# Spreading of the first norm's gain: the load moved to the Activation queue and the copy out of PSUM shared by two engines

A Trainium2 kernel in raw Bass, reviewed for correctness before it was run.

## The reference

~~~python
import jax, jax.numpy as jnp
from jax import lax
import numpy as np
D_MODEL = 1024
BATCH = 1
SEQ = 1024
DEPTH = 1
D_MIX = D_MODEL
D_CONV = D_MIX // 2
N_CONV_HEADS = 8
CONV_WIDTH = 31
D_POOL = D_MIX - D_CONV
POOL_WINDOWS = (2, 4, 8, 16)
N_POOL_GROUPS = len(POOL_WINDOWS)
POOL_GROUP_DIM = D_POOL // N_POOL_GROUPS
D_IN = 2 * D_CONV + D_POOL
D_FF = 2816
FFN_CONV_WIDTH = 3
EPS = 1e-6
kernel_name = "hybrid_conformer_pool_convffn_block"
def _rmsnorm(x, g):
    xf = x.astype(jnp.float32)
    y = xf * lax.rsqrt(jnp.mean(xf * xf, axis=-1, keepdims=True) + EPS)
    return (y * g.astype(jnp.float32)).astype(x.dtype)
def _layernorm(x, g, b):
    xf = x.astype(jnp.float32)
    mu = jnp.mean(xf, axis=-1, keepdims=True)
    xc = xf - mu
    var = jnp.mean(xc * xc, axis=-1, keepdims=True)
    y = xc * lax.rsqrt(var + EPS) * g.astype(jnp.float32) + b.astype(jnp.float32)
    return y.astype(x.dtype)
def _causal_dwconv(x, w, b):
    k, c = w.shape
    y = lax.conv_general_dilated(
        x, w[:, None, :].astype(x.dtype), window_strides=(1,),
        padding=((k - 1, 0),), dimension_numbers=("NWC", "WIO", "NWC"),
        feature_group_count=c)
    return y + b
def _conformer_conv_mixer(a_val, a_gate, conv_w, conv_b, ln_g, ln_b):
    h = a_val * jax.nn.sigmoid(a_gate)
    h = _causal_dwconv(h, conv_w, conv_b)
    h = _layernorm(h, ln_g, ln_b)
    return jax.nn.silu(h)
def _multiscale_pool_mixer(xb, pool_w, pool_scale):
    bsz, s, _ = xb.shape
    xg = xb.reshape(bsz, s, N_POOL_GROUPS, POOL_GROUP_DIM).astype(jnp.float32)
    cs = jnp.cumsum(xg, axis=1)
    pos = jnp.arange(1, s + 1, dtype=jnp.float32)
    outs = []
    for gi, w in enumerate(POOL_WINDOWS):
        c = cs[:, :, gi]
        lag = jnp.pad(c[:, : s - w], ((0, 0), (w, 0), (0, 0)))
        cnt = jnp.minimum(pos, float(w))[None, :, None]
        outs.append((c - lag) / cnt - xg[:, :, gi])
    d = jnp.stack(outs, axis=2).astype(xb.dtype)
    y = jnp.einsum("bsgc,gcd->bsgd", d, pool_w).reshape(bsz, s, D_POOL)
    return y * pool_scale
def setup_inputs(seed: int = 0) -> dict:
    key = jax.random.key(seed)
    ks = jax.random.split(key, 17)
    f32 = jnp.float32
    L = DEPTH
    def nrm(k, shape, scale):
        return jax.random.normal(k, shape, f32) * scale
    return {
        "x": jax.random.normal(ks[0], (BATCH, SEQ, D_MODEL), f32),
        "norm_mix_g": 1.0 + nrm(ks[1], (L, D_MODEL), 0.05),
        "w_in": nrm(ks[2], (L, D_MODEL, D_IN), D_MODEL ** -0.5),
        "conv_a_w": nrm(ks[3], (L, CONV_WIDTH, D_CONV), CONV_WIDTH ** -0.5),
        "conv_a_b": nrm(ks[4], (L, D_CONV), 0.02),
        "ln_a_g": 1.0 + nrm(ks[5], (L, D_CONV), 0.05),
        "ln_a_b": nrm(ks[6], (L, D_CONV), 0.02),
        "pool_w": nrm(ks[7], (L, N_POOL_GROUPS, POOL_GROUP_DIM, POOL_GROUP_DIM), POOL_GROUP_DIM ** -0.5),
        "pool_scale": 1.0 + nrm(ks[8], (L, D_POOL), 0.1),
        "w_out": nrm(ks[9], (L, D_MIX, D_MODEL), D_MIX ** -0.5),
        "norm_ffn_g": 1.0 + nrm(ks[10], (L, D_MODEL), 0.05),
        "w_up": nrm(ks[11], (L, D_MODEL, 2 * D_FF), D_MODEL ** -0.5),
        "conv_f_w": nrm(ks[12], (L, FFN_CONV_WIDTH, D_FF), FFN_CONV_WIDTH ** -0.5),
        "conv_f_b": nrm(ks[13], (L, D_FF), 0.02),
        "w_down": nrm(ks[14], (L, D_FF, D_MODEL), D_FF ** -0.5),
        "norm_final_g": 1.0 + nrm(ks[15], (D_MODEL,), 0.05),
    }
def reference(x, norm_mix_g, w_in, conv_a_w, conv_a_b, ln_a_g, ln_a_b, pool_w,
              pool_scale, w_out, norm_ffn_g, w_up, conv_f_w, conv_f_b, w_down,
              norm_final_g):
    for l in range(DEPTH):
        h = _rmsnorm(x, norm_mix_g[l])
        proj = h @ w_in[l]
        a_val, a_gate, b_in = jnp.split(proj, [D_CONV, 2 * D_CONV], axis=-1)
        ya = _conformer_conv_mixer(a_val, a_gate, conv_a_w[l], conv_a_b[l],
                                   ln_a_g[l], ln_a_b[l])
        yb = _multiscale_pool_mixer(b_in, pool_w[l], pool_scale[l])
        x = x + jnp.concatenate([ya, yb], axis=-1) @ w_out[l]
        h = _rmsnorm(x, norm_ffn_g[l])
        gate, val = jnp.split(h @ w_up[l], 2, axis=-1)
        gate = _causal_dwconv(gate, conv_f_w[l], conv_f_b[l])
        x = x + (jax.nn.silu(gate) * val) @ w_down[l]
    return _rmsnorm(x, norm_final_g)
_drawn_inputs = setup_inputs
def setup_inputs(seed=0):
    import zlib
    import numpy as np
    out = dict(_drawn_inputs(seed))
    spreads = {}
    factors = {'conv_a_b': 3.925, 'ln_a_b': 7.258, 'conv_f_b': 6.64}
    for name, (base, spread) in spreads.items():
        noise = np.random.default_rng([zlib.crc32(name.encode()), seed]).standard_normal(out[name].shape)
        drawn = base * np.exp(spread * noise) if base else spread * noise
        out[name] = __import__('jax').numpy.asarray(drawn.astype(out[name].dtype))
    for name, factor in factors.items():
        out[name] = (out[name] * factor).astype(out[name].dtype)
    return out
~~~

## The kernel before

This version passed the check below.

Parts that the change does not touch are left out, as marked.

~~~python
from contextlib import ExitStack
import concourse.bass as bass
from concourse import mybir
P = 128
BANK = 512
F32 = mybir.dt.float32
F32R = mybir.dt.float32r
ALU = mybir.AluOpType
ACT = mybir.ActivationFunctionType
def hybrid_block(nc, x, norm_mix_g, w_in, conv_a_w, conv_a_b, ln_a_g, ln_a_b, pool_w, pool_scale,
                 w_out, norm_ffn_g, w_up, conv_f_w, conv_f_b, w_down, norm_final_g, out):
    _, SEQ, D = x.shape
    DEPTH, TAPS, D_CONV = conv_a_w.shape
    GROUPS, GDIM = pool_w.shape[1:3]
    D_FF = w_down.shape[1]
    FTAPS = conv_f_w.shape[1]
    WINDOWS = (2, 4, 8, 16)
    EPS = 1e-6
    KT = D // P
    TT = SEQ // P
    HALF = SEQ // 2
    HT = TT // 2
    CT = D_CONV // P
    FT = D_FF // P
    CHUNKS = FT // 2
# ... lines 26 to 39 left out
    CONV_SLOT = 3
    SLOT, J = {}, {}
    SLOTS = {
# ... lines 43 to 51 left out
    PE_ORDER = [
# ... lines 53 to 64 left out
    J_CONST, J_GAIN = J["const",], J["gain",]
    J_T1, J_OUT, J_T2 = ([J[kind, m] for m in range(TT)] for kind in ("t1", "out", "t2"))
    J_IN = [J["in", n] for n in range(2 * CT + GROUPS)]
    J_POOL = [J["pool", n] for n in range(GROUPS)]
    J_LN, J_BACK = ([[J[kind, h, b] for b in range(2)] for h in range(2)] for kind in ("ln", "back"))
    FACTORS = 7
    REST = (T1, T2, T3, T4, B22)
    LAST = CHUNKS - 1
    BLOCKS = [("up", 0, B11), ("up", 1, B11), ("up", 0, B21), ("up", 1, B21)]
# ... lines 74 to 82 left out
    STREAM = [key for i in range(LAST) for key in mixed(i)]
# ... lines 84 to 94 left out
    BLOCK = {key: n for n, key in enumerate(BLOCKS)}
    FIRST_LO = 4
    RING_W = 6
    EARLY = RING_W + 2
# ... lines 99 to 116 left out
    IN_COLS = (0, D_CONV, W2, D_CONV + W2, 2 * D_CONV + W2, 2 * D_CONV)
    OUT_ROWS = (0, 2, 6, 4)
    U_OUT = len(IN_COLS)
    U_FFN = U_OUT + len(OUT_ROWS)
    W_SLOT = (0, 1, 2, 0, 1, 2, 0, 1, 2, 3)
    POOL_UNITS = 3
    def half_count(q, t):
        return 2 * t + q + 1 if q < 2 else 2 * q + t + 1
    with ExitStack() as ctx:
        def sb(name, shape, dt=F32):
            return ctx.enter_context(nc.sbuf_tensor(name, shape, dt))
        def sem(name):
            return ctx.enter_context(nc.semaphore(name))
        ROWS = TAPS + 4
        BIAS, LN_G, LN_B, SCALE = range(TAPS, ROWS)
        HEAD = (TAPS + 1) * CT
        FROWS = (FTAPS + 1) * FT
        REST_ROWS = FROWS + (ROWS - TAPS - 1) * CT
        RING = 8
        def shared(name, shape, dt):
            with nc.sbuf_tensor(name, shape, dt) as view:
                pass
            return view
        act_hi = sb("act_hi", [P, KT, SEQ], F32R)
        act_lo_f = shared("act_lo_f", [P, KT, SEQ], F32)
        act_lo = sb("act_lo", [P, KT, SEQ], F32R)
        with ExitStack() as mixer:
            def early(name, shape, dt=F32):
                return mixer.enter_context(nc.sbuf_tensor(name, shape, dt))
# ... lines 146 to 149 left out
            with nc.sbuf_tensor("pw_hi", [P, GROUPS, P], F32R) as pw_hi:
                with nc.sbuf_tensor("pw_lo", [P, GROUPS, P], F32R) as pw_lo:
                    pass
            gain = early("gain", [P, D])
            prod = early("prod", [P, RING, HALF])
            conv = early("conv", [P, 2, CT, HALF])
# ... lines 156 to 169 left out
        with nc.sbuf_tensor("last_hi", [P, SEQ], F32R) as last_hi:
            with nc.sbuf_tensor("unused", [P, SEQ], F32):
                with nc.sbuf_tensor("junk", [P, 2, SEQ], F32) as junk:
# ... lines 173 to 191 left out
        edge = sb("edge", [P, WINDOWS[-1]])
        gain_part = sb("gain_part", [P, KT])
        eps = sb("eps", [P, 1])
        warm = sb("warm", [P, 1])
        warm_end = sb("warm_end", [P, 1])
        IN, FFN, FINAL, LN = range(4)
# ... lines 198 to 218 left out
        def factor_raw(f, k):
            low, high = slice(0, HALF), slice(HALF, SEQ)
            return {B11: gate_raw(f)[:, low], T1: gate_raw(f)[:, low], T2: gate_raw(f)[:, low],
                    T3: value_raw(f)[:, low], B21: gate_raw(f)[:, high], T4: gate_raw(f)[:, high],
# ... lines 223 to 242 left out
            return s12_f[:, 0, :] if f == 0 else s12_f[:, 1, :] if f % 2 else a11_lo_f[:, :]
        def gv_bufs(f):
            if f % 2 == 0:
                return last_hi[:, :], even[:, :], even_f[:, :]
            return odd_hi[:, :], odd[:, :], odd_f[:, :]
        WHOLE = (FT - 2, FT - 1)
        def part_operand(k):
            low, high = slice(0, HALF), slice(HALF, SEQ)
            return {0: (a11_hi[:, :], a11_lo[:, :]), 1: (s12_hi[:, 1, :], s12[:, 1, :]),
                    2: (s34_hi[:, 0, :], s34[:, 0, :]), 3: (odd_hi[:, high], odd[:, high]),
                    4: (odd_hi[:, low], odd[:, low]), 5: (s12_hi[:, 0, :], s12[:, 0, :]),
                    6: (s34_hi[:, 1, :], s34[:, 1, :])}[k]
        PART_INTO = ((0, 0), (0, 1), (1, 1), (1, 0), (0, 0), (1, 1), (0, 1))
        PART_BEFORE = (4, 6, 5, 3, 0, 2, 1)
        slot = [ctx.enter_context(nc.psum_tensor(f"slot{s}", [P, 2 * BANK], F32)) for s in range(4)]
        def slot_of(n):
            return slot[SLOT[n]]
        consts_loaded = sem("consts_loaded")
        pool_w_loaded = sem("pool_w_loaded")
        gain_part_loaded = sem("gain_part_loaded")
        gain_made = sem("gain_made")
        gain_loaded = sem("gain_loaded")
        half_loaded = [sem(f"half_loaded{n}") for n in range(4)]
        x_loaded = [sem(f"x_loaded{m}") for m in range(TT)]
        raw_loaded = [sem(f"raw_loaded{b}") for b in range(2)]
        stored = [sem(f"stored{b}") for b in range(4)]
        ident_ready = sem("ident_ready")
        small_ready = sem("small_ready")
        pe_done = sem("pe_done")
        chan_ready = sem("chan_ready")
        hi_done = sem("hi_done")
        lo_done = sem("lo_done")
        lo_pool_done = sem("lo_pool_done")
        pw_done = sem("pw_done")
        squares_done = sem("squares_done")
        std_done = sem("std_done")
        rstd_done = sem("rstd_done")
        normed = sem("normed")
        act_hi_done = sem("act_hi_done")
        act_lo_done = sem("act_lo_done")
        gate_half_done = sem("gate_half_done")
        sig_half_done = sem("sig_half_done")
        u_half_done = sem("u_half_done")
# ... lines 286 to 363 left out
        POOL_TILES = (2, TT - 3)
        def out_count(m):
            return sum(k not in POOL_TILES for k in range(m + 1))
        HI_PIECES = [
# ... lines 368 to 372 left out
        LO_PIECES = [
# ... lines 374 to 378 left out
        HI_DONE = {piece: n + 1 for n, piece in enumerate(HI_PIECES)}
        LO_DONE = {piece: n + 1 for n, piece in enumerate(LO_PIECES)}
        JOINED = {(0, 0): 1, (0, 1): 1, (1, 0): 2, (1, 1): 2, (2, 0): 3, (2, 1): 3, (3, 0): 4, (3, 1): 4}
        LIGHT = {(0, 0): 5, (0, 1): 20, (1, 0): 11, (2, 0): 11, (1, 1): 12, (3, 0): 10, (2, 1): 14, (3, 1): 14}
        FIRST_TAPS = [(0, 0), (0, 1), (1, 0), (1, 1), (2, 0), (2, 1), (3, 0), (3, 1)]
        PRODUCTS = [
# ... lines 385 to 395 left out
        ADDS = [
# ... lines 397 to 412 left out
        WINDOW_STEPS = [sum(2 * (k + 1) for k in range(g, GROUPS)) for g in range(GROUPS)]
        read = {J_CONST: (chan_ready, 2), J_GAIN: (gain_made, 1)}
        def t1_low(m, parts=(0, 1)):
            return max(LO_DONE["t1", m, r] for r in parts) if m < HT else LO_DONE["t1", m]
# ... lines 417 to 425 left out
                read[J_BACK[h][b]] = (act_lo_done, max(LO_DONE["ya", h, 2 * b + c] for c in range(2)))
        for m in range(TT):
            read[J_OUT[m]] = (x1_done, m + 1)
            read[J_T2[m]] = (act_lo_done, LO_DONE["t2", m]) if m < HT else (a22_ready, m - HT + 1)
        def half_of(buf, columns, t):
            if columns:
                return buf.rearrange("p (k n) -> p k n", k=KT)[:, :, t * P:(t + 1) * P]
            return buf[:, t * D:(t + 1) * D]
        def whole(buf, columns):
            return buf.rearrange("p (k n) -> p k n", k=KT if columns else 2)
        U2, U3, V1, G1, V0 = range(5)
        def sum_count(f, n):
            early = {(1, U2): 5, (1, U3): 6, (0, V0): 7}
            return early[f, n] if (f, n) in early else 5 * f + n + 1
        def lo_count(n):
            return n - FIRST_LO + 1
        def tile_of(m):
            q = m - HT
            return q, slice(m * P, (m + 1) * P), slice(q * P, (q + 1) * P)
        def psum_half(n, b):
            return slot_of(n)[:, b * BANK:(b + 1) * BANK].rearrange("p (k n) -> p k n", k=HT)
        block = ctx.enter_context(nc.Block())
        @block.sync
        def _(sp):
            def load_x(m):
                sp.dma_start(x_sb[:, m, :], x_rows[:, m, :]).then_inc(x_loaded[m], 16)
            def load_gain(src):
                sp.dma_start(gain[:, :], src.broadcast_to([P, D])).then_inc(gain_loaded, 16)
            def load_unit(q):
                if q >= 2 + POOL_UNITS:
                    sp.wait_ge(lo_done, 2 * (q - 2 - POOL_UNITS) + 2)
                elif q >= 2:
                    sp.wait_ge(lo_pool_done, half_count(q - 2, 1))
                if q < U_OUT:
                    src = w_in_v[:, :, IN_COLS[q]:IN_COLS[q] + W2]
                else:
                    src = w_out_v[:, OUT_ROWS[q - U_OUT]:OUT_ROWS[q - U_OUT] + 2, :]
                sp.dma_start(whole(raw[:, q % 2, :], q < U_OUT), src).then_inc(raw_loaded[q % 2], 16)
            def load_half(q, t):
                at = IN_COLS[q] + t * P
                sp.dma_start(half_of(raw[:, q, :], True, t), w_in_v[:, :, at:at + P]).then_inc(half_loaded[2 * q + t], 16)
            def load_gate(f):
                if f > 1:
                    sp.wait_ge(block_lo, lo_count(BLOCK["up", 0 if f == 2 else f - 1, T4]))
                src = w_up_v[:, :, f * P:(f + 1) * P]
                sp.dma_start(gate_raw(f).rearrange("p (k n) -> p k n", k=KT), src)\
                  .then_inc(gate1_loaded if f == 1 else gate_loaded, 16)
            def load_value(f, a):
                if f > 1:
                    sp.wait_ge(block_lo, lo_count(BLOCK["up", 0 if f == 2 else f - 1, B22 if a else T3]))
                src = w_up_v[:, a * HT:(a + 1) * HT, D_FF + f * P:D_FF + (f + 1) * P]
                sp.dma_start(value_raw(f)[:, a * HALF:(a + 1) * HALF].rearrange("p (k n) -> p k n", k=HT), src)\
                  .then_inc((value1_loaded if f == 1 else value_loaded)[a], 16)
            def load_up(f):
                load_value(f, 0)
                load_gate(f)
                load_value(f, 1)
            def load_down(i, kk):
                if i == 0:
                    last_read = ("up", 1, B22 if kk else T4)
                else:
                    last_read = ("part", i - 1, 6 if kk else 5)
                sp.wait_ge(block_lo, lo_count(BLOCK[last_read]))
                sp.dma_start(raw[:, 1, kk * SEQ:(kk + 1) * SEQ], w_down_v[:, 2 * i + kk, :])\
                  .then_inc(down_loaded[kk], 16)
            sp.dma_start(gain_part[:, :], norm_mix_g.rearrange("a (p c) -> (a p) c", p=P)).then_inc(gain_part_loaded, 16)
            for m in range(HT):
                load_x(m)
            load_half(0, 0)
            load_half(1, 0)
            load_x(HT)
            load_x(HT + 1)
            load_half(0, 1)
            load_x(HT + 2)
            load_x(HT + 3)
            load_half(1, 1)
            def load_rows(dst, at, src):
                rows = src.rearrange("r (c p) -> (r c) p", p=P)
                n = rows.shape[0]
                sp.dma_start(dst[at:at + n, :], rows).then_inc(consts_loaded, 16)
                return at + n
            load_rows(head_rows, load_rows(head_rows, 0, conv_a_w[0]), conv_a_b)
            at = load_rows(rest_rows, load_rows(rest_rows, 0, conv_f_w[0]), conv_f_b)
            for v in (ln_a_g, ln_a_b, pool_scale):
                at = load_rows(rest_rows, at, v)
            sp.dma_start(pw_raw, pool_w_v).then_inc(pool_w_loaded, 16)
            for q in range(2, U_FFN):
                load_unit(q)
            sp.wait_ge(pe_done, J_POOL[-1] + 1)
            load_gain(norm_ffn_g)
            sp.wait_ge(lo_done, 2 * (U_FFN - POOL_UNITS) - 2)
            load_up(0)
            sp.wait_ge(lo_done, 2 * (U_FFN - POOL_UNITS))
            load_gate(1)
            load_value(1, 0)
            load_value(1, 1)
            for j in range(CT):
                for h in range(2):
                    sp.wait_ge(conv_done[h], JOINED[j, h])
                load_x(HT + j)
            load_up(2)
# ... lines 527 to 535 left out
            load_down(LAST, 1)
            sp.wait_ge(pe_done, J["up", FT - 1, B22] + 1)
            sp.dma_start(final_gain[:, :], norm_final_g.rearrange("(a d) -> a d", a=1).broadcast_to([P, D]))\
              .then_inc(final_gain_loaded, 16)
            for m in range(TT - 1):
                if m in POOL_TILES:
                    sp.wait_ge(pool_out_ready, POOL_TILES.index(m) + 1)
                else:
                    sp.wait_ge(out_ready, out_count(m))
                sp.dma_start(out_rows[:, m, :], raw[:, m % 4 // 2, (m % 2) * D:(m % 2 + 1) * D])\
                  .then_inc(stored[m % 4], 16)
            for c in range(2):
                sp.wait_ge(out_ready, out_count(TT - 2) + 1 + c)
                sp.dma_start(out_rows[:, TT - 1, c * BANK:(c + 1) * BANK],
                             raw[:, 1, D + c * BANK:D + (c + 1) * BANK]).then_inc(stored[3], 16)
            for b in range(4):
                sp.wait_ge(stored[b], 16 * (3 if b == 3 else 2))
        @block.gpsimd
        def _(pool):
# ... lines 555 to 606 left out
            def s4_begin(m):
                q, cols, pair = tile_of(m)
                pool.wait_ge(s2_sum, q + 1)
                nc.gpsimd.tensor_tensor(sums_f[:, q, S4, 1], act_hi[:, HT:KT, pair].bitcast(F32),
                                        sums_f[:, q, S2, 1], ALU.subtract).then_inc(s4_part, 1)
            def s4_complete(m):
                q, cols, pair = tile_of(m)
                pool.wait_ge(s4_part, q + 1)
                nc.gpsimd.tensor_tensor(sums_f[:, q, S4, 1], sums_f[:, q, S4, 1],
                                        act_lo[:, HT:KT, pair].bitcast(F32), ALU.add).then_inc(s4_sum, 1)
            def low(*key):
                n = BLOCK[key]
# ... lines 619 to 807 left out
        def _(act):
            def norm_std(row, m):
# ... lines 810 to 819 left out
                nc.scalar.activation(std[:, row, m:m + 1], sumsq[:, row, m:m + 1], ACT.Sqrt,
                                     bias=eps[:, 0:1], scale=1.0 / D).then_inc(std_done, 1)
            def transposed_hi(n, m, rows=slice(0, KT)):
                act.wait_ge(pe_done, n + 1)
                nc.scalar.activation(act_hi[:, rows, m * P:(m + 1) * P],
                                     slot_of(n)[:, :].rearrange("p (k n) -> p k n", k=KT)[:, rows, :],
                                     ACT.Copy).then_inc(act_hi_done, 1)
            def half_hi(q, t):
                s, columns = W_SLOT[q], q < U_OUT
                last_user = {(3, 0): J_IN[0], (3, 1): J_IN[2], (4, 0): J_IN[1], (4, 1): J_IN[3], (5, 0): J_IN[4], (5, 1): J_IN[6]}
                for b in range(2):
                    last_user |= {(6, b): J_IN[7], (7, b): J_IN[9], (8, b): J_IN[2 * CT + 3]}
                if q < 2:
                    act.wait_ge(half_loaded[2 * q + t], 16)
                else:
                    act.wait_ge(raw_loaded[q % 2], 16 * (q // 2))
                if (q, t) in last_user:
                    act.wait_ge(pe_done, last_user[q, t] + 1)
                elif q == U_FFN - 1:
                    act.wait_ge(act_lo_done, LO_DONE["diff", GROUPS - 1])
                nc.scalar.activation(half_of(w_hi[s][:, :], columns, t),
                                     half_of(raw[:, q % 2, :], columns, t), ACT.Copy).then_inc(hi_done, 1)
            act.wait_ge(small_ready, 1)
            nc.scalar.activation(warm[:, :], eps[:, :], ACT.Sqrt)
            def t1_hi(m):
                transposed_hi(J_T1[m], m)
            def t1_half_hi(m, r):
                transposed_hi(J_T1[m], m, slice(r * HT, (r + 1) * HT))
            def consts_out(b):
                consts = slot_of(J_CONST)
                if b == 0:
                    act.wait_ge(pe_done, J_CONST + 1)
                    nc.scalar.activation(chan_head[:, :], consts[:, 0:HEAD], ACT.Copy).then_inc(chan_ready, 1)
                else:
                    nc.scalar.activation(chan_rest[:, :], consts[:, BANK:BANK + REST_ROWS],
                                         ACT.Copy).then_inc(chan_ready, 1)
            def first_sigmoid():
                act.wait_ge(gate_half_done, 2)
                act.wait_ge(pe_done, J_T1[6] + 1)
                nc.scalar.activation(tmp[:, 0, 0:HALF], slot_of(J_IN[1])[:, 0:HALF], ACT.Sigmoid)\
                  .then_inc(sig_half_done, 1)
            def pool_w_hi():
                act.wait_ge(pool_w_loaded, 16)
                act.wait_ge(normed, TT)
                nc.scalar.activation(pw_hi[:, :, :], pw_raw, ACT.Copy).then_inc(pw_done, 1)
            def gate_sigmoid(j):
                n = J_IN[2 * j + 1]
# ... lines 867 to 869 left out
                a = HALF if j == 0 else 0
                nc.scalar.activation(tmp[:, j % 2, a:SEQ], slot_of(n)[:, a:SEQ], ACT.Sigmoid).then_inc(sig_done, 1)
            def pool_tokens(g):
                n = J_IN[2 * CT + GROUPS - 1 - g]
                act.wait_ge(pe_done, n + 1)
                a = HALF if g == 1 else 0
                nc.scalar.activation(tokens[:, g, a:SEQ], slot_of(n)[:, a:SEQ], ACT.Copy).then_inc(tokens_ready, 1)
            def pool_tokens_half():
                n = J_IN[2 * CT + 2]
                act.wait_ge(tokens_half_made, 1)
                nc.scalar.activation(tokens[:, 1, 0:HALF], slot_of(n)[:, 0:HALF], ACT.Copy)\
                  .then_inc(tokens_half_read, 1)
            def first_tap(j, h):
# ... lines 883 to 894 left out
            def product(j, h, s):
# ... lines 896 to 906 left out
                nc.scalar.activation(prod[:, (n - 1) % RING, a - h * HALF:HALF], u[:, j, a - s:(h + 1) * HALF - s],
                                     ACT.Copy, scale=chan_col(j, TAPS - 1 - s)).then_inc(product_done, 1)
            def products(j, h, first, end):
                for s in range(first, end):
# ... lines 911 to 916 left out
            def ln_z(h, i):
                a = h * HT
                act.wait_ge(ln_shift_done, 2 * h + i // 2 + 1)
                bank = slice((i % 2) * BANK, (i % 2 + 1) * BANK)
                nc.scalar.activation(conv[:, h, i, :], slot_of(J_LN[h][i // 2])[:, bank], ACT.Identity,
                                     bias=shift[:, a + i:a + i + 1],
                                     scale=rstd[:, LN, a + i:a + i + 1]).then_inc(z_done, 1)
            def ln_silu(h, j):
                n = J_BACK[h][j // 2]
                y = slot_of(n)[:, (j % 2) * BANK:(j % 2 + 1) * BANK]
                act.wait_ge(pe_done, n + 1)
                nc.scalar.activation(y, y, ACT.Silu, scale=chan_col(j, LN_G),
                                     bias=chan_col(j, LN_B)).then_inc(silu_done, 1)
                act.wait_ge(silu_done, h * CT + j + 1)
                nc.scalar.activation(act_hi[:, j, h * HALF:(h + 1) * HALF], y,
                                     ACT.Copy).then_inc(act_hi_done, 1)
            def diff_hi(n):
                g = GROUPS - 1 - n
                act.wait_ge(pe_done, J_IN[-1] + 1)
                act.wait_ge(d_step, 3 * (n + 1))
                nc.scalar.activation(act_hi[:, CT + g, :], tokens[:, g, :], ACT.Copy).then_inc(act_hi_done, 1)
            def pool_output(n):
                g = GROUPS - 1 - n
                act.wait_ge(pe_done, J_POOL[n] + 1)
                nc.scalar.activation(act_hi[:, CT + g, :], slot_of(J_POOL[n])[:, :], ACT.Copy,
                                     scale=chan_col(g, SCALE)).then_inc(act_hi_done, 1)
            def block_high(*key):
# ... lines 944 to 969 left out
                else:
                    act.wait_ge(pe_done, block_used(block_before(n)))
                nc.scalar.activation(block_at(n, 0), block_raw(n), ACT.Copy).then_inc(block_hi, 1)
            def a22_high(m):
                q, cols, pair = tile_of(m)
                act.wait_ge(pe_done, J_T2[m] + 1)
                nc.scalar.activation(act_lo_f[:, HT:KT, cols], psum_half(J_T2[m], 1), ACT.Copy)\
                  .then_inc(a22_copied, 1)
                nc.scalar.activation(act_hi[:, HT:KT, cols], psum_half(J_T2[m], 1), ACT.Copy)\
                  .then_inc(a22_hi_done, 1)
            def s1_high(m):
                q, cols, pair = tile_of(m)
                act.wait_ge(s1_sum, q + 1)
                nc.scalar.activation(act_hi[:, 0:HT, cols], act_lo_f[:, 0:HT, cols], ACT.Copy).then_inc(s1_hi_done, 1)
            def s2_high(m):
                q, cols, pair = tile_of(m)
                act.wait_ge(s2_sum, q + 1)
                nc.scalar.activation(sums[:, q, S2, 0], sums_f[:, q, S2, 1], ACT.Copy).then_inc(s2_hi_done, 1)
            def s3_high(m):
                q, cols, pair = tile_of(m)
                act.wait_ge(s3_sum, q + 1)
                nc.scalar.activation(sums[:, q, S3, 0], sums_f[:, q, S3, 1], ACT.Copy).then_inc(s3_hi_done, 1)
            def s4_high(m):
                q, cols, pair = tile_of(m)
                act.wait_ge(s4_sum, q + 1)
                nc.scalar.activation(sums[:, q, S4, 0], sums_f[:, q, S4, 1], ACT.Copy).then_inc(s4_hi_done, 1)
            def t2_std(m):
                act.wait_ge(x1_done, m + 1)
# ... lines 998 to 1000 left out
            def p1_copy(f):
                act.wait_ge(pe_done, J["up", f, B11] + 1)
                if f >= 2:
                    g = 0 if f == 2 else f - 1
                    act.wait_ge(sum_step, sum_count(g, V0))
                nc.scalar.activation(u2_buf(f), slot[gate_slot(f)][:, 0:BANK], ACT.Copy).then_inc(p1_copied, 1)
            def last_tap(f):
                act.wait_ge(pe_done, J["up", f, B21] + 1)
# ... lines 1009 to 1019 left out
            def gv_high(f):
                act.wait_ge(gated, f + 1)
                if f == FT - 2:
                    act.wait_ge(pe_done, J["up", FT - 1, B22] + 1)
                nc.scalar.activation(gv_bufs(f)[0], gv_bufs(f)[2], ACT.Copy).then_inc(gv_hi_done, 1)
            def a11_high(i):
                act.wait_ge(gated, 2 * i + 1)
                if i:
                    act.wait_ge(pe_done, J["part", i - 1, 0, 1] + 1)
                nc.scalar.activation(a11_hi[:, :], even_f[:, 0:HALF], ACT.Copy).then_inc(a11_hi_done, 1)
            def d3_high(i):
                act.wait_ge(d3_sum, i + 1)
                nc.scalar.activation(s34_hi[:, 0, :], s34_f[:, 0, :], ACT.Copy).then_inc(d3_hi_done, 1)
            def odd_high(i):
                act.wait_ge(gated, 2 * i + 2)
                nc.scalar.activation(odd_hi[:, :], odd_f[:, :], ACT.Copy).then_inc(odd_hi_done, 1)
            def d12_high(i):
                act.wait_ge(d2_sum, i + 1)
                if i == 0:
                    act.wait_ge(pe_done, J["up", 2, B11] + 1)
                nc.scalar.activation(s12_hi[:, :, :], s12_f[:, :, :], ACT.Copy).then_inc(d12_hi_done, 1)
            def d4_high(i):
                act.wait_ge(d4_sum, i + 1)
                nc.scalar.activation(s34_hi[:, 1, :], s34_f[:, 1, :], ACT.Copy).then_inc(d4_hi_done, 1)
            def high(f, k):
                block_high("up", f, k)
            def down_high(i, b):
                block_high("down", i, b)
            def t2_hi(m):
                transposed_hi(J_T2[m], m)
            norm_std(IN, 0)
            norm_std(IN, 1)
            norm_std(IN, 2)
            norm_std(IN, 3)
            t1_half_hi(0, 1)
            half_hi(0, 0)
            t1_half_hi(0, 0)
            t1_half_hi(1, 1)
            t1_half_hi(1, 0)
            t1_half_hi(2, 0)
            half_hi(1, 0)
            t1_half_hi(3, 0)
            norm_std(IN, 4)
            t1_half_hi(2, 1)
            t1_half_hi(3, 1)
            norm_std(IN, 5)
            half_hi(0, 1)
            t1_hi(4)
            norm_std(IN, 6)
            half_hi(1, 1)
            t1_hi(5)
            norm_std(IN, 7)
# ... lines 1072 to 1318 left out
            for m in range(TT - 1):
                act.wait_ge(x2_done, m + 1)
                norm_std(FINAL, m)
                if m in POOL_TILES:
                    act.wait_ge(rstd_done, 2 * TT + m + 1)
                    nc.scalar.activation(x_sb[:, m, :], slot[down_slot(m)][:, :], ACT.Copy,
                                         scale=rstd[:, FINAL, m:m + 1]).then_inc(scaled, 1)
            def half_squares(c, total):
                act.wait_ge(x2_done, TT + c)
                act.wait_ge(squares_done, 3 * TT - 1 + c)
                cols = slice(c * BANK, (c + 1) * BANK)
                nc.scalar.activation(junk[:, 1, cols], slot[down_slot(TT - 1)][:, cols], ACT.Square, accum_out=total).then_inc(squares_done, 1)
            first_sum, first_mean = sumsq[:, IN, 0:1], std[:, IN, 0:1]
# ... lines 1332 to 1334 left out
              .then_inc(half_sum_done, 1)
            half_squares(1, sumsq[:, FINAL, TT - 1:TT])
            act.wait_ge(squares_done, 3 * TT + 1)
            act.wait_ge(half_sum_done, 1)
            nc.scalar.activation(std[:, FINAL, TT - 1:TT], sumsq[:, FINAL, TT - 1:TT], ACT.Sqrt,
                                 bias=first_mean, scale=1.0 / D).then_inc(std_done, 1)
        @block.vector
        def _(dve):
            def norm_apply(row, m):
                n = row * TT + m + 1
                if row == IN and m >= 2:
                    dve.wait_ge(pe_done, J_T1[m - 2] + 1)
                dve.wait_ge(std_done, n)
                nc.vector.reciprocal(rstd[:, row, m:m + 1], std[:, row, m:m + 1]).then_inc(rstd_done, 1)
                dve.wait_ge(rstd_done, n)
                if row == FINAL:
                    dve.wait_ge(final_gain_loaded, 16)
                elif row == FFN:
                    dve.wait_ge(gain_loaded, 16)
                else:
                    dve.wait_ge(gain_made, 1)
                if row == FINAL:
                    if m >= 4:
                        dve.wait_ge(stored[m % 4], 16)
                    dst, done = raw[:, m % 4 // 2, (m % 2) * D:(m % 2 + 1) * D], out_ready
                else:
                    dst, done = tmp[:, m % 2, :], normed
                g = final_gain if row == FINAL else gain
                src = slot[down_slot(m)][:, :] if row == FINAL else x_sb[:, m, :]
                nc.vector.scalar_tensor_tensor(dst, src, rstd[:, row, m:m + 1], g[:, :],
                                               ALU.mult, ALU.mult).then_inc(done, 1)
            def gain_out():
                dve.wait_ge(pe_done, J_GAIN + 1)
                nc.vector.tensor_copy(gain[:, :].rearrange("p (q c) -> p c q", c=KT),
                                      slot_of(J_GAIN)[:, :].rearrange("p (c q) -> p c q", c=KT)).then_inc(gain_made, 1)
            def transposed_lo(n, m, count, rows=slice(0, KT)):
                dve.wait_ge(act_hi_done, count)
                cols = slice(m * P, (m + 1) * P)
                nc.vector.tensor_tensor(act_lo[:, rows, cols],
                                        slot_of(n)[:, :].rearrange("p (k n) -> p k n", k=KT)[:, rows, :],
                                        act_hi[:, rows, cols].bitcast(F32), ALU.subtract).then_inc(act_lo_done, 1)
            def unit_lo(q, t):
                s, columns = W_SLOT[q], q < U_OUT
                dve.wait_ge(hi_done, 2 * q + t + 1)
                nc.vector.tensor_tensor(half_of(w_lo[s][:, :], columns, t),
                                        half_of(raw[:, q % 2, :], columns, t),
                                        half_of(w_hi[s][:, :].bitcast(F32), columns, t),
                                        ALU.subtract).then_inc(lo_done, 1)
            def t1_lo(m):
                transposed_lo(J_T1[m], m, HI_DONE["t1", m])
            def t1_half_lo(m, r):
                transposed_lo(J_T1[m], m, HI_DONE["t1", m, r], slice(r * HT, (r + 1) * HT))
            taps_made = {}
            conv_count = [0]
            last_step = {}
            def tap(j, h):
# ... lines 1391 to 1426 left out
            def make_u(j, half=None):
# ... lines 1428 to 1430 left out
                a, e = (0, SEQ) if half is None else (half * HALF, (half + 1) * HALF)
                nc.vector.tensor_tensor(u[:, j, a:e], slot_of(J_IN[2 * j])[:, a:e], tmp[:, j % 2, a:e],
                                        ALU.mult).then_inc(u_half_done if half == 0 else u_done, 1)
            def pool_difference(g):
# ... lines 1435 to 1448 left out
            def ln_stat(h, i):
                n = J_LN[h][i // 2]
                dve.wait_ge(pe_done, n + 1)
                nc.vector.bn_stats(bn[:, h * HT + i, :], slot_of(n)[:, (i % 2) * BANK:(i % 2 + 1) * BANK])\
                  .then_inc(ln_stat_done, 1)
            def ln_aggr(h, b):
# ... lines 1455 to 1465 left out
            def ya_lo(h, j):
                cols = slice(h * HALF, (h + 1) * HALF)
                dve.wait_ge(act_hi_done, HI_DONE["ya", h, j])
                nc.vector.tensor_tensor(act_lo[:, j, cols],
                                        slot_of(J_BACK[h][j // 2])[:, (j % 2) * BANK:(j % 2 + 1) * BANK],
                                        act_hi[:, j, cols].bitcast(F32), ALU.subtract)\
                  .then_inc(act_lo_done, 1)
            def x1(m):
                dve.wait_ge(pe_done, J_OUT[m] + 1)
                if m >= HT:
                    dve.wait_ge(x_loaded[m], 32)
                nc.vector.tensor_tensor(x_sb[:, m, :], x_sb[:, m, :], slot_of(J_OUT[m])[:, :],
                                        ALU.add).then_inc(x1_done, 1)
            def t2_lo(m):
# ... lines 1480 to 1485 left out
            def yb_lo(n):
                g = GROUPS - 1 - n
                dve.wait_ge(act_hi_done, HI_DONE["yb", n])
                nc.vector.scalar_tensor_tensor(act_lo[:, CT + g, :], slot_of(J_POOL[n])[:, :],
                                               chan_col(g, SCALE), act_hi[:, CT + g, :].bitcast(F32),
                                               ALU.mult, ALU.subtract).then_inc(act_lo_done, 1)
# ... lines 1492 to 1496 left out
            def s1_make(m):
                q, cols, pair = tile_of(m)
                dve.wait_ge(a22_copied, q + 1)
                nc.vector.tensor_tensor(act_lo_f[:, 0:HT, cols], psum_half(J_T2[m], 0), act_lo_f[:, HT:KT, cols],
                                        ALU.add).then_inc(s1_sum, 1)
            def s2_make(m):
# ... lines 1503 to 1507 left out
            def a22_low(m):
# ... lines 1509 to 1511 left out
                nc.vector.tensor_tensor(act_lo[:, HT:KT, cols], psum_half(J_T2[m], 1),
                                        act_hi[:, HT:KT, cols].bitcast(F32), ALU.subtract).then_inc(a22_ready, 1)
            def s1_low(m):
                q, cols, pair = tile_of(m)
# ... lines 1516 to 1948 left out
        def _(pe):
# ... lines 1950 to 1969 left out
            def gain_rows():
                pe.wait_ge(gain_part_loaded, 16)
                pe.wait_ge(ident_ready, 2)
                slot_read(J_GAIN)
# ... lines 1974 to 1984 left out
            def t1(m):
                pe.wait_ge(ident_ready, 2)
                transpose_tile(J_T1[m], m, m + 1)
            def column_part(ps, s, t, h, rows=range(KT)):
                w = [whole(b[s][:, :], True)[:, :, t * P:(t + 1) * P] for b in (w_hi, w_lo)]
                for k in rows:
# ... lines 1991 to 2047 left out
            LAST_TILE = (7, 7)
# ... lines 2049 to 2330 left out
_INS = ["x", "norm_mix_g", "w_in", "conv_a_w", "conv_a_b", "ln_a_g", "ln_a_b", "pool_w", "pool_scale",
        "w_out", "norm_ffn_g", "w_up", "conv_f_w", "conv_f_b", "w_down", "norm_final_g"]
def kernel(**inputs):
# ... lines 2334 to 2339 left out
    for name in _INS:
        a = np.ascontiguousarray(inputs[name])
        arrays[f"in_{name}"] = a
        args.append(nc.dram_tensor(f"in_{name}", a.shape, mybir.dt.from_np(a.dtype), kind="ExternalInput").ap())
    out = nc.dram_tensor("out_0", inputs["x"].shape, F32, kind="ExternalOutput").ap()
# ... lines 2345 to 2348 left out
~~~

## The change

The first RMSNorm needs its gain replicated on every partition. TensorE builds it in PSUM and it must then be copied, reordered, into `gain`. The change shortens this start-up path in two ways. It issues the small `gain_part` load from the idle Activation queue, so the `x` loads go first on the Sync queue. It also gives half of the PSUM copy to ScalarE while VectorE does the other half, with a new semaphore `gain_rest_made` that VectorE waits for before it applies the gain.

~~~diff
--- before.py
+++ after.py
@@ -260,8 +260,9 @@
         consts_loaded = sem("consts_loaded")
         pool_w_loaded = sem("pool_w_loaded")
         gain_part_loaded = sem("gain_part_loaded")
         gain_made = sem("gain_made")
+        gain_rest_made = sem("gain_rest_made")
         gain_loaded = sem("gain_loaded")
         half_loaded = [sem(f"half_loaded{n}") for n in range(4)]
         x_loaded = [sem(f"x_loaded{m}") for m in range(TT)]
         raw_loaded = [sem(f"raw_loaded{b}") for b in range(2)]
@@ -443,8 +444,12 @@
             q = m - HT
             return q, slice(m * P, (m + 1) * P), slice(q * P, (q + 1) * P)
         def psum_half(n, b):
             return slot_of(n)[:, b * BANK:(b + 1) * BANK].rearrange("p (k n) -> p k n", k=HT)
+        def gain_columns(columns):
+            return gain[:, :].rearrange("p (q c) -> p c q", c=KT)[:, columns, :]
+        def gain_spread(columns):
+            return slot_of(J_GAIN)[:, :].rearrange("p (c q) -> p c q", c=KT)[:, columns, :]
         block = ctx.enter_context(nc.Block())
         @block.sync
         def _(sp):
             def load_x(m):
@@ -487,9 +492,8 @@
                     last_read = ("part", i - 1, 6 if kk else 5)
                 sp.wait_ge(block_lo, lo_count(BLOCK[last_read]))
                 sp.dma_start(raw[:, 1, kk * SEQ:(kk + 1) * SEQ], w_down_v[:, 2 * i + kk, :])\
                   .then_inc(down_loaded[kk], 16)
-            sp.dma_start(gain_part[:, :], norm_mix_g.rearrange("a (p c) -> (a p) c", p=P)).then_inc(gain_part_loaded, 16)
             for m in range(HT):
                 load_x(m)
             load_half(0, 0)
             load_half(1, 0)
@@ -838,10 +842,15 @@
                 elif q == U_FFN - 1:
                     act.wait_ge(act_lo_done, LO_DONE["diff", GROUPS - 1])
                 nc.scalar.activation(half_of(w_hi[s][:, :], columns, t),
                                      half_of(raw[:, q % 2, :], columns, t), ACT.Copy).then_inc(hi_done, 1)
+            act.dma_start(gain_part[:, :], norm_mix_g.rearrange("a (p c) -> (a p) c", p=P)).then_inc(gain_part_loaded, 16)
             act.wait_ge(small_ready, 1)
             nc.scalar.activation(warm[:, :], eps[:, :], ACT.Sqrt)
+            def gain_rest():
+                act.wait_ge(pe_done, J_GAIN + 1)
+                columns = slice(HT, KT)
+                nc.scalar.activation(gain_columns(columns), gain_spread(columns), ACT.Copy).then_inc(gain_rest_made, 1)
             def t1_hi(m):
                 transposed_hi(J_T1[m], m)
             def t1_half_hi(m, r):
                 transposed_hi(J_T1[m], m, slice(r * HT, (r + 1) * HT))
@@ -1046,8 +1055,9 @@
             def down_high(i, b):
                 block_high("down", i, b)
             def t2_hi(m):
                 transposed_hi(J_T2[m], m)
+            gain_rest()
             norm_std(IN, 0)
             norm_std(IN, 1)
             norm_std(IN, 2)
             norm_std(IN, 3)
@@ -1352,8 +1362,9 @@
                 elif row == FFN:
                     dve.wait_ge(gain_loaded, 16)
                 else:
                     dve.wait_ge(gain_made, 1)
+                    dve.wait_ge(gain_rest_made, 1)
                 if row == FINAL:
                     if m >= 4:
                         dve.wait_ge(stored[m % 4], 16)
                     dst, done = raw[:, m % 4 // 2, (m % 2) * D:(m % 2 + 1) * D], out_ready
@@ -1364,10 +1375,10 @@
                 nc.vector.scalar_tensor_tensor(dst, src, rstd[:, row, m:m + 1], g[:, :],
                                                ALU.mult, ALU.mult).then_inc(done, 1)
             def gain_out():
                 dve.wait_ge(pe_done, J_GAIN + 1)
-                nc.vector.tensor_copy(gain[:, :].rearrange("p (q c) -> p c q", c=KT),
-                                      slot_of(J_GAIN)[:, :].rearrange("p (c q) -> p c q", c=KT)).then_inc(gain_made, 1)
+                columns = slice(0, HT)
+                nc.vector.tensor_copy(gain_columns(columns), gain_spread(columns)).then_inc(gain_made, 1)
             def transposed_lo(n, m, count, rows=slice(0, KT)):
                 dve.wait_ge(act_hi_done, count)
                 cols = slice(m * P, (m + 1) * P)
                 nc.vector.tensor_tensor(act_lo[:, rows, cols],
~~~

## The check

The check is the build for the chip, then a run in the instruction-level simulator with its race detector on. The run must end, and the outputs must be finite and agree with the reference within bounds. The ways it can end:

A. it passes
B. a data race: two accesses to the same memory (SBUF, PSUM or DRAM) that nothing orders, a PSUM bank conflict among them
C. a semaphore race: a wait that different increments can meet, or an increment or clear that is not ordered with a wait and can change what the wait sees
D. deadlock or hang: instructions wait on each other for ever, whether the build finds the cycle, the simulator stops, or the run times out
E. NaN or inf turns up in an output or on the way
F. wrong values: finite, but they differ from the reference by more than the check allows
G. a read of memory that was never written or still holds another tile's data, or an access out of bounds
H. the build refuses the kernel: no space, an operand or instruction that the hardware rules do not allow, or a check of the builder such as low-precision accumulation
I. the chip stops the program with an error

## The review, before the run

**PSUM slot of `J_GAIN`, the riskiest point.** The slot now has two readers, yet `read` still says `J_GAIN: (gain_made, 1)`. That count covers only VectorE's half, so the slot's next writer does not wait directly for ScalarE.

An indirect order exists. `norm_apply(IN, m)` now waits `gain_rest_made` before the instruction that increments `normed`. `t1(m)` passes `m + 1` to `transpose_tile`, which is the count of normed tiles. Every PE step from `t1(0)` on therefore follows ScalarE's read.

Only a step placed between the gain step and `t1(0)` that uses the same slot would escape. The constants step is one candidate. Its rows are loaded after all eight `x` tiles and four weight halves, so putting it ahead of `t1(0)` would stall the start. `PE_ORDER` is not shown, and this place deserves the least trust.

**PSUM banks.** `gain_spread` views the slot as `(c q)` with c = 8 and q = 128. Columns 0..3 are fp32 elements 0..511, which is the first bank, and columns 4..7 are 512..1023, the second. VectorE takes `slice(0, HT)` and ScalarE takes `slice(HT, KT)`, with HT = 4 and KT = 8. The two engines read different banks, so there is no collision. Both wait `pe_done >= J_GAIN + 1`.

**Writes into `gain`.** `gain_columns` has step 1 over c and step 8 over q. VectorE writes words 0..3 of each group of eight and ScalarE writes words 4..7. The sets are disjoint and together cover all 1024 words.

They interleave at 16 bytes with no order between them, so the detector must work on exact bytes. The old kernel already relied on this. ScalarE wrote `std[:, row, m:m+1]` for one tile with nothing to order it against VectorE reading the neighbouring 4-byte column. `load_half(0, 1)` also fills strips between those that `half_hi(0, 0)` reads.

**Readers of `gain`.** The IN branch of `norm_apply` waits both `gain_made` and `gain_rest_made`, and the FFN branch waits `gain_loaded`. The later `load_gain(norm_ffn_g)` waits `pe_done >= J_POOL[-1] + 1`. That follows the t1 steps, and so follows both copies and every IN read.

**Semaphores.** `gain_rest_made` gets one increment and is waited at 1. `gain_part_loaded` still gets one DMA increment of 16, and PE waits for 16. No other count moves. `act_hi_done`, `hi_done`, `std_done` and `squares_done` are not touched by `gain_rest`, so the `HI_DONE` tables stay valid. One more semaphore should fit, judging by the declarations shown.

**Deadlock.** ScalarE issues the `gain_part` DMA before any wait, then waits `small_ready`, then waits in `gain_rest` for PE. PE's gain step waits `gain_part_loaded` and `ident_ready`. None of these should need `norm_std`, which now follows `gain_rest`: the `gain_part` DMA is issued before any wait. VectorE's wait for `gain_rest_made` is met without VectorE doing anything first. There is no cycle.

**Legality of the DMA.** A plain fp32 [128, 8] load from the Activation queue is an ordinary HWDGE copy, with no cast or accumulate. The source view is unchanged.

**Operands and numerics.** Both ScalarE patterns are [128, 4, 128] fp32, PSUM in and SBUF out. `ACT.Copy` out of PSUM with a rearranged view is already used in `transposed_hi`. An fp32 copy keeps the value. The mapping gain[q·8+c] ← slot[c·128+q] is the old one, restricted to a subset of c. No word of `gain` stays unwritten before it is read.

**Helpers.** `gain_columns` and `gain_spread` are defined before the block, with `J_GAIN`, `slot_of` and `KT` in scope.

A 91%, B 5%, C 0.5%, D 1.5%, E 0.3%, F 0.7%, G 0.3%, H 0.6%, I 0.1%

Forecast: A

## The result

The version passed the check.

## An earlier try

An earlier version of this change failed with a data race:

~~~text
PsumBankConflict: PSUM bank conflict (core 0): Activation READ(slot2) and the earlier DVE READ(slot2) both use PSUM bank 5, partitions 0-31, and nothing orders them: the earlier instruction is DVE instruction #1 and engine Activation is only synchronized with DVE instructions through #0. Two engines may not access one 2048-byte PSUM bank within the same 32-partition quadrant at the same time, reads included and whether or not their bytes overlap (here partitions 0-127 on DVE and 0-127 on Activation): the bank is one single-ported RAM per partition and the hardware does not arbitrate. On trn2 the NEFF runs to completion and NRT reports TRAINIUM_NC_ERROR_TYPE_PSUM_COLLISION (NRT_EXEC_COMPLETED_WITH_ERR, code 1004), a colliding read can return corrupted data and a colliding Activation or DVE write is mostly dropped; measured for every pairing of a PE write, an Activation read or write and a DVE read or write in one block, clean across quadrants and across banks. Order the two with a semaphore wait, or put them on different banks. (neuron-cc's scheduler fences such pairs, in a pass concourse does not run; Tile serializes the accesses to each PSUM bank.)
[cut]
~~~

From that version to this one:

~~~diff
--- before.py
+++ after.py
@@ -842,19 +842,19 @@
                 elif q == U_FFN - 1:
                     act.wait_ge(act_lo_done, LO_DONE["diff", GROUPS - 1])
                 nc.scalar.activation(half_of(w_hi[s][:, :], columns, t),
                                      half_of(raw[:, q % 2, :], columns, t), ACT.Copy).then_inc(hi_done, 1)
             act.dma_start(gain_part[:, :], norm_mix_g.rearrange("a (p c) -> (a p) c", p=P)).then_inc(gain_part_loaded, 16)
             act.wait_ge(small_ready, 1)
             nc.scalar.activation(warm[:, :], eps[:, :], ACT.Sqrt)
             def gain_rest():
                 act.wait_ge(pe_done, J_GAIN + 1)
-                columns = slice(KT - 2, KT)
+                columns = slice(HT, KT)
                 nc.scalar.activation(gain_columns(columns), gain_spread(columns), ACT.Copy).then_inc(gain_rest_made, 1)
             def t1_hi(m):
                 transposed_hi(J_T1[m], m)
             def t1_half_hi(m, r):
                 transposed_hi(J_T1[m], m, slice(r * HT, (r + 1) * HT))
             def consts_out(b):
                 consts = slot_of(J_CONST)
                 if b == 0:
                     act.wait_ge(pe_done, J_CONST + 1)
@@ -1370,19 +1370,19 @@
                     dst, done = raw[:, m % 4 // 2, (m % 2) * D:(m % 2 + 1) * D], out_ready
                 else:
                     dst, done = tmp[:, m % 2, :], normed
                 g = final_gain if row == FINAL else gain
                 src = slot[down_slot(m)][:, :] if row == FINAL else x_sb[:, m, :]
                 nc.vector.scalar_tensor_tensor(dst, src, rstd[:, row, m:m + 1], g[:, :],
                                                ALU.mult, ALU.mult).then_inc(done, 1)
             def gain_out():
                 dve.wait_ge(pe_done, J_GAIN + 1)
-                columns = slice(0, KT - 2)
+                columns = slice(0, HT)
                 nc.vector.tensor_copy(gain_columns(columns), gain_spread(columns)).then_inc(gain_made, 1)
             def transposed_lo(n, m, count, rows=slice(0, KT)):
                 dve.wait_ge(act_hi_done, count)
                 cols = slice(m * P, (m + 1) * P)
                 nc.vector.tensor_tensor(act_lo[:, rows, cols],
                                         slot_of(n)[:, :].rearrange("p (k n) -> p k n", k=KT)[:, rows, :],
                                         act_hi[:, rows, cols].bitcast(F32), ALU.subtract).then_inc(act_lo_done, 1)
             def unit_lo(q, t):
                 s, columns = W_SLOT[q], q < U_OUT
~~~

## Which parts matter

Each of these was run through the same check:

- the change without its part at lines 491 to 491 (from `sp.dma_start(gain_part[:, :], norm_mix_g.rearrange("a (p c) -> (a p) c`) of the kernel before: failed with a data race ("RaceCondition: Single-core race (core 0) / WRITE(gain_part) without proper synchronization with prior op WRITE(gain_part) that updates gain_part_loaded to 16, but this WRITE only waited on gain_part_loaded >= 0. Both are SDMA packets (numbered per (queue, engine) ring, over the whole run, in the order their producers registered them): prior is packets on HWDGE queue of SP (qSPDynamicHW) engines 0,1,2,3,4,5,6,7,8,9,10,11,12,13,14,15 (#0 on engine 0); current is packets on HWDGE queue of Activation (qActDynamicHW) engines 0,1,2,3,4,5,6,7,8,9,10,11,12,13,14")
- the change without its part at lines 1356 to 1369 (from `if row == FINAL:`) of the kernel before: failed with a data race ("PsumBankConflict: PSUM bank conflict (core 0): Activation READ(slot2) and the earlier DVE READ(slot2) both use PSUM bank 5, partitions 0-31, and nothing orders them: the earlier instruction is DVE instruction #1 and engine Activation is only synchronized with DVE instructions through #0. Two engines may not access one 2048-byte PSUM bank within the same 32-partition quadrant at the same time, reads included and whether or not their bytes overlap (here partitions 0-127 on DVE and 0-127 on Activation): the bank is one single-ported RAM per partition and th")

## Why

**The split of the PSUM copy.** `gain_spread` views the slot as `(c q)` with c = 8 and q = 128, so column c covers fp32 words c·128 to c·128+127. A bank holds `BANK` = 512 words. VectorE's `columns = slice(0, HT)` reads words 0 to 511, and ScalarE's `columns = slice(HT, KT)` reads words 512 to 1023. Each engine therefore has a bank to itself. Nothing orders the two copies: both wait only for `pe_done`, `J_GAIN + 1`. The bank boundary alone keeps them legal.

The earlier try shows how small the slip is. It divided the same eight columns as `slice(0, KT - 2)` and `slice(KT - 2, KT)`. VectorE then read words 0 to 767 and ScalarE words 768 to 1023. No word was shared, but words 512 to 767 lie in the same bank as ScalarE's part. The tool refused it: "both use PSUM bank 5, partitions 0-31, and nothing orders them". Moving the cut to `HT` was the whole difference between that version and this one.

The run without the part at lines 1356 to 1369 gives the same report. Counted against the diff, that part holds both the added `dve.wait_ge(gain_rest_made, 1)` and the narrowing of `gain_out`. Without it VectorE copies all eight columns and so reads the second bank too. The run shows that the narrowing is needed. It does not test the wait alone.

**The writes into `gain`.** `gain_columns` gives VectorE words 0 to 3 of every group of eight and ScalarE words 4 to 7. The writes interleave but never share a byte, and the detector accepted them unordered.

**The readers of `gain`.** In the IN branch of `norm_apply`, `dve.wait_ge(gain_made, 1)` covers VectorE's half and `dve.wait_ge(gain_rest_made, 1)` covers ScalarE's. Without the second, ScalarE's half would be ordered before `scalar_tensor_tensor` only through `std_done`, which ScalarE increments in `norm_std`, after `gain_rest` in its program order; whether that would be enough is not shown. Dropping that line alone was not run.

**Reuse of the slot.** The table still says `J_GAIN: (gain_made, 1)`, which names only VectorE's copy. The lines shown suggest that order with ScalarE's read goes a longer way: ScalarE increments `gain_rest_made`, VectorE waits for it before the instruction that increments `normed`, and `t1(m)` passes `m + 1` to `transpose_tile`. The pass says that no unordered writer of the slot was found. Which PE step next writes it, and by which wait it is held, stands in lines left out.

**The moved load.** `gain_part` is now loaded by `act.dma_start`, and the line on the Sync queue is gone. With that line kept, the run failed: two DMAs wrote `gain_part`, and the later one "only waited on gain_part_loaded >= 0". Each of them adds 16, so `pe.wait_ge(gain_part_loaded, 16)` could also be met by increments from either load. The removal is as necessary as the addition.

**No deadlock.** ScalarE issues the load before its first wait. It then waits for `small_ready` and, in `gain_rest`, for PE. PE's shown waits for the gain step are `gain_part_loaded` and `ident_ready`; what `slot_read(J_GAIN)` waits for is not shown. Since the run ended, none of these needs `norm_std`, which comes later on ScalarE.

**Not settled.** No run isolates the `gain_rest_made` wait or replaces the count in `read`. No timing is shown, so whether the start became shorter is open.

## On a chip

The PSUM page of the Trainium skill reports pairs of engines on different banks as clean on trn2, so the split itself should carry over to a chip. This kernel was not shown running on one. Whether the moved load and the shared copy save any time there rests on nothing shown.

## The review in hindsight

The forecast was right, and the deciding step was the bank arithmetic: columns 0 to 3 as "the first bank", 4 to 7 as "the second", and from that "The two engines read different banks, so there is no collision." The earlier try failed on exactly this boundary, so the step was the correct one to work out with numbers.

The review also saw that `read` names only VectorE's copy and traced the indirect order through `normed` and `t1`. It reads `m + 1` in `transpose_tile` as the count of normed tiles without the body of that function, and says that `PE_ORDER` is not shown. The pass agrees with that trace but does not prove each link.

The count for `gain_part_loaded`, "one DMA increment of 16", depends on the removed Sync line. The run that kept that line confirms that this mattered. No real flaw is visible.

## What to carry to other kernels

When a copy out of PSUM is divided between two engines, put the cut on a 2 KiB bank boundary and convert both slices to word ranges: disjoint words in one bank and one 32-partition quadrant still conflict, reads against reads included, unless a wait orders them. Narrow the old engine's range in the same change that adds the new engine. When a load moves to another queue, check that the old one is gone, since two unordered loads into one buffer race.
